# A change to a kernel

A Trainium2 kernel in Tile for eight cores. Each change is traced through the code before it is run; then its result is given, and at the end why.

## The inputs

From the reference program:

~~~python
D_MODEL = 2048
BATCH = 1
SEQ = 512
DEPTH = 1
DEC_BATCH = 1
DEC_SEQ = 256
PAST_LEN = 128
MIX_WIDTH = D_MODEL
ATTN_HEAD_DIM = 128
ATTN_WIDTH = MIX_WIDTH // 2
ATTN_HEADS = ATTN_WIDTH // ATTN_HEAD_DIM
DILATED_PATTERNS = ((128, 1), (512, 4), (2048, 16))
ATTN_BLOCK = 64
DN_KEY_DIM = 128
DN_VAL_DIM = 128
DN_VAL_WIDTH = MIX_WIDTH - ATTN_WIDTH
DN_HEADS = DN_VAL_WIDTH // DN_VAL_DIM
DN_KEY_WIDTH = DN_HEADS * DN_KEY_DIM
DN_CONV_CH = 2 * DN_KEY_WIDTH + DN_VAL_WIDTH
CONV_WIDTH = 5
CHUNK = 64
N_DIR = 2
PROJ_SIZES = (ATTN_WIDTH, ATTN_WIDTH, ATTN_WIDTH, ATTN_WIDTH,
              DN_KEY_WIDTH, DN_KEY_WIDTH, DN_VAL_WIDTH, DN_VAL_WIDTH,
              N_DIR * DN_HEADS, N_DIR * DN_HEADS)
PROJ_WIDTH = sum(PROJ_SIZES)
NORM_EPS = 1e-6
NEG_BIG = -1e30
kernel_name = 'hybrid_dilated_attn_gated_deltanet_encoder'
_drawn_inputs = setup_float32
def setup_float32(seed: int = 0) -> dict:
    key = jax.random.key(0)
    ks = jax.random.split(key, 11)
    f32 = jnp.float32
    x_prompt = jax.random.normal(ks[0], (BATCH, SEQ, D_MODEL), f32)
    x_sample = jax.random.normal(ks[1], (DEC_BATCH, DEC_SEQ, D_MODEL), f32)
    norm_in_gain = 1.0 + 0.02 * jax.random.normal(ks[2], (DEPTH, D_MODEL), f32)
    w_in = jax.random.normal(ks[3], (DEPTH, D_MODEL, PROJ_WIDTH), f32) * (D_MODEL ** -0.5)
    conv_w = jax.random.normal(ks[4], (DEPTH, CONV_WIDTH, DN_CONV_CH), f32) * (CONV_WIDTH ** -0.5)
    a_log = jnp.log(jax.random.uniform(ks[5], (DEPTH, N_DIR, DN_HEADS), f32, minval=1.0, maxval=16.0))
    dt = jnp.exp(jax.random.uniform(ks[6], (DEPTH, N_DIR, DN_HEADS), f32,
                                    minval=float(np.log(1e-3)), maxval=float(np.log(1e-1))))
    dt_bias = dt + jnp.log(-jnp.expm1(-dt))
    delta_norm_gain = 1.0 + 0.02 * jax.random.normal(ks[7], (DEPTH, DN_VAL_DIM), f32)
    w_out = jax.random.normal(ks[8], (DEPTH, MIX_WIDTH, D_MODEL), f32) * (MIX_WIDTH ** -0.5)
    final_norm_gain = 1.0 + 0.02 * jax.random.normal(ks[9], (D_MODEL,), f32)
    return {'x_prompt': x_prompt, 'x_sample': x_sample, 'norm_in_gain': norm_in_gain, 'w_in': w_in,
            'conv_w': conv_w, 'a_log': a_log, 'dt_bias': dt_bias, 'delta_norm_gain': delta_norm_gain,
            'w_out': w_out, 'final_norm_gain': final_norm_gain}
def setup_float32(seed=0):
    import zlib
    import numpy as np
    out = dict(_drawn_inputs(seed))
    spreads = {}
    factors = {'norm_in_gain': 4.217, 'delta_norm_gain': 6.963, 'final_norm_gain': 2.786}
    for name, (base, spread) in spreads.items():
        noise = np.random.default_rng([zlib.crc32(name.encode()), seed]).standard_normal(out[name].shape)
        drawn = base * np.exp(spread * noise) if base else spread * noise
        out[name] = jnp.asarray(drawn.astype(out[name].dtype))
    for name, factor in factors.items():
        out[name] = (out[name] * factor).astype(out[name].dtype)
    return out
def setup_inputs():
    return {k: jnp.asarray(v).astype(jnp.bfloat16) for k, v in setup_float32(0).items()}
~~~

## The kernel

This version passes the check below.

~~~python
import math
import numpy as np
import concourse.bass as bass
from concourse import mybir
BF = mybir.dt.bfloat16
F32 = mybir.dt.float32
ALU = mybir.AluOpType
ACT = mybir.ActivationFunctionType
D = 2048
KT = 16
NT = 6
NINST = 12
BIG = 1e30
def input_shard_spec():
    return {}
def _np_bf16(a):
    import ml_dtypes
    return np.ascontiguousarray(a).astype(ml_dtypes.bfloat16)
def _bias_strips():
    p = np.arange(128)[:, None]
    f = np.arange(896)[None, :]
    d = np.abs(f - 384 - p)
    c = (d <= 64).astype(np.float64) + ((d % 4 == 0) & (d <= 256)) + ((d % 16 == 0) & (d <= 1024))
    strips = []
    for h in range(8):
        slope = 2.0 ** (-(h + 1))
        v = np.where(c > 0, -slope * d + np.log(np.maximum(c, 1)), -BIG) * math.sqrt(128.0)
        strips.append(v)
    return np.stack(strips).astype(np.float32)
def _merge_masks():
    p = np.arange(128)[:, None]
    f = np.arange(128)[None, :]
    out = np.zeros((2, 7, 128, 128))
    for li, b in enumerate([1, 2, 4, 8, 16, 32, 64]):
        same = (p // (2 * b)) == (f // (2 * b))
        plow = (p // b) % 2
        flow = (f // b) % 2
        out[0, li] = same & (plow == 1) & (flow == 0)
        out[1, li] = same & (plow == 0) & (flow == 1)
    return out
def kernel(tc, ins, outs):
    nc = tc.nc
    pid = nc.partition_id()
    V, S, G, PE = nc.vector, nc.scalar, nc.gpsimd, nc.tensor
    p = np.arange(128)[:, None]
    f = np.arange(128)[None, :]
    strips_d = nc.inline_tensor(_bias_strips(), name="c_strips")
    f32c = np.zeros((128, 2, 128), np.float32)
    f32c[:, 0] = np.where(p <= f, 0, -BIG)
    f32c[:, 1] = np.where(p >= f, 0, -BIG)
    f32c_d = nc.inline_tensor(f32c, name="c_f32")
    mm = _merge_masks()
    bfc = np.zeros((128, 7, 128))
    bfc[:, 0] = p == f
    bfc[:, 1] = 1.0
    bfc[:, 2] = p <= f
    bfc[:, 3] = p >= f
    bfc[:, 4] = (p // 32) == (f // 32)
    bfc[:, 5] = mm[1, 5]
    bfc[:, 6] = mm[0, 5]
    bfc_d = nc.inline_tensor(_np_bf16(bfc), name="c_bf")
    ident_d = nc.inline_tensor(_np_bf16(np.eye(128)), name="c_id")
    cmp_c = np.zeros((128, 11, 32))
    cmp_c[:, 0] = (p % 32) == f[:, :32]
    for d in range(2):
        for li in range(5):
            full = mm[d, li]
            for q in range(4):
                blk = full[q * 32:(q + 1) * 32, q * 32:(q + 1) * 32]
                cmp_c[q * 32:(q + 1) * 32, 1 + d * 5 + li] = blk.T if li == 0 else -blk
    cmp_d = nc.inline_tensor(_np_bf16(cmp_c), name="c_cmp")
    x_p, x_s, w_in, conv_w = ins["x_prompt"], ins["x_sample"], ins["w_in"], ins["conv_w"]
    w_out = ins["w_out"]
    def xrows(t):
        return x_p[0, t * 128:(t + 1) * 128, :] if t < 4 else x_s[0, (t - 4) * 128:(t - 3) * 128, :]
    ctx = []
    def pool(**kw):
        cm = tc.tile_pool(**kw)
        ctx.append(cm)
        return cm.__enter__()
    C = pool(name="const", bufs=1)
    X = pool(name="xw", bufs=1)
    R3 = pool(name="rot", bufs=6)
    psA = pool(name="psA", bufs=2, space=bass.MemoryType.PSUM)
    psB = pool(name="psB", bufs=3, space=bass.MemoryType.PSUM)
    psC = pool(name="psC", bufs=3, space=bass.MemoryType.PSUM)
    def bank(dtype=F32, pl=None):
        pl = pl or psB
        n = 512 if dtype == F32 else 1024
        return pl.tile([128, n], dtype, name="bk")
    wblk = {}
    G_AQ, G_AK, G_AV, G_AG, G_DQ, G_DK, G_DV, G_DG = range(8)
    SLOT = {G_DG: 0, G_AG: 4096, G_DK: 8192, G_DQ: 12288, G_DV: 16384, G_AK: 20480, G_AQ: 24576, G_AV: 28672}
    def load_w(g, q=nc.sync):
        w = X.tile([128, KT, 128], BF, name=f"w{g}", offset=SLOT[g])
        q.dma_start(out=w[:], in_=w_in[0, :, bass.ds(pid * 128 + g * 1024, 128)].rearrange("(k p) c -> p k c", p=128))
        wblk[g] = w
    def gain_w(g, eng, parts):
        n = KT // parts
        for k0 in range(0, KT, n):
            eng.tensor_tensor(wblk[g][:, k0:k0 + n, :], wblk[g][:, k0:k0 + n, :],
                              gcols[:, k0:k0 + n].unsqueeze(2).broadcast_to([128, n, 128]), op=ALU.mult)
    xT = C.tile([128, KT, 768], BF, name="xT", tag="big")
    PAIRS = ((512, x_s, 0), (0, x_p, 0), (256, x_p, 256))
    def load_xT(pi, k0=0, nk=KT):
        lo, src, r0 = PAIRS[pi]
        nc.sync.dma_start_transpose(out=xT[:, k0:k0 + nk, lo:lo + 256], in_=src[0, r0:r0 + 256, k0 * 128:(k0 + nk) * 128])
    idt = C.tile([128, 128], BF, name="idt")
    nc.sync.dma_start(out=idt[:], in_=ident_d[:, :])
    ident = idt[:]
    rows_t = C.tile([32, 128], BF, name="rows")
    nc.sync.dma_start(out=rows_t[0:16, :], in_=ins["norm_in_gain"][0, :].rearrange("(k c) -> k c", c=128))
    load_xT(0, 0, 8)
    load_w(G_DK, nc.scalar)
    load_xT(0, 8, 8)
    load_xT(1)
    wab = C.tile([128, KT, 32], BF, name="wab")
    nc.scalar.dma_start(out=wab[:], in_=w_in[0, :, 8192:8224].rearrange("(k p) c -> p k c", p=128))
    for g in range(3):
        nc.scalar.dma_start(out=rows_t[16 + g * 5:21 + g * 5, :], in_=conv_w[0, :, bass.ds(pid * 128 + g * 1024, 128)])
    nc.scalar.dma_start(out=rows_t[31:32, :], in_=ins["delta_norm_gain"][:, :])
    load_xT(2)
    load_w(G_DV)
    bfc_t = C.tile([128, 7, 128], BF, name="bfc")
    nc.sync.dma_start(out=bfc_t[:], in_=bfc_d[:, :, :])
    al_t = C.tile([128, 2, 8], BF, name="al")
    nc.sync.dma_start(out=al_t[:], in_=ins["a_log"][0:1, :, :].broadcast_to([128, 2, 8]))
    dt_t = C.tile([128, 2, 8], BF, name="dt")
    nc.sync.dma_start(out=dt_t[:], in_=ins["dt_bias"][0:1, :, :].broadcast_to([128, 2, 8]))
    f32c_t = C.tile([128, 2, 128], F32, name="f32c")
    nc.sync.dma_start(out=f32c_t[:], in_=f32c_d[:, :, :])
    load_w(G_DQ)
    cmp_t = C.tile([128, 11, 32], BF, name="cmp")
    nc.sync.dma_start(out=cmp_t[:], in_=cmp_d[:, :, :])
    for g in (G_AK, G_AQ, G_AV):
        load_w(g)
    strip = C.tile([128, 896], F32, name="strip")
    nc.sync.dma_start(out=strip[:], in_=strips_d[bass.ds(pid, 1), :, :].rearrange("o p f -> p (o f)"))
    for g in (G_AG, G_DG):
        load_w(g)
    xres = C.tile([128, NT, 256], BF, name="xres")
    nc.sync.dma_start(out=xres[:, 0:4, :], in_=x_p[0, :, bass.ds(pid * 256, 256)].rearrange("(t p) c -> p t c", p=128))
    nc.sync.dma_start(out=xres[:, 4:6, :], in_=x_s[0, :, bass.ds(pid * 256, 256)].rearrange("(t p) c -> p t c", p=128))
    fgain = C.tile([128, 256], BF, name="fgain")
    nc.sync.dma_start(out=fgain[:], in_=ins["final_norm_gain"][bass.ds(pid * 256, 256)].unsqueeze(0).broadcast_to([128, 256]))
    wo = X.tile([128, KT, 256], BF, name="wo", offset=8192)
    nc.sync.dma_start(out=wo[:], in_=w_out[0, :, bass.ds(pid * 256, 256)].rearrange("(k p) c -> p k c", p=128))
    pw = C.tile([128, 1], F32, name="pw")
    G.memset(pw[:], -0.5)
    ones_t = C.tile([128, 1], BF, name="ones_t")
    G.memset(ones_t[:], 1.0)
    Ze = C.tile([128, NINST, 128], BF, name="Ze")
    Xe = C.tile([128, NINST, 128], BF, name="Xe")
    Ye = C.tile([128, NINST, 128], BF, name="Ye")
    G.memset(Ze[:], 0.0)
    G.memset(Xe[:], 0.0)
    G.memset(Ye[:], 0.0)
    def rsqrt_cols(out, in_, n):
        G.tensor_tensor(out, in_, pw[:].broadcast_to([128, n]), op=ALU.pow)
    def flat(ap):
        return ap.rearrange("p a b -> p (a b)")
    def hilo(col, n):
        hl = R3.tile([128, 2, n], BF, name=f"hl{n}")
        V.tensor_copy(hl[:, 0, :], col)
        V.tensor_tensor(hl[:, 1, :], col, hl[:, 0, :], op=ALU.subtract)
        return hl
    def row_bcast(ps, col, n):
        hl = hilo(col, n)
        for i in range(n):
            for h in range(2):
                PE.matmul(ps[:, i * 128:(i + 1) * 128], lhsT=hl[:, h, i:i + 1].broadcast_to([128, 128]), rhs=ident,
                          start=(h == 0), stop=(h == 1))
    last_act = {}
    def act_after(inst, *keys):
        for k in keys:
            for prev in last_act.get(k, []):
                tc.add_manual_dep(inst.ins, prev.ins.name,
                                  mybir.DependencyInfo(mybir.DependencyClass.NoSync, mybir.DependencyReason.DATA),
                                  reason="table order")
        return inst
    def act_mark(key, inst):
        last_act.setdefault(key, []).append(inst)
        return inst
    rstd = C.tile([128, NT], F32, name="rstd")
    rowb = C.tile([128, 768], F32, name="rowb")
    cols = C.tile([128, 32], F32, name="cols")
    gcols = cols[:, 0:16]
    wb = psA.tile([128, 512], F32, name="bk")
    for i in range(22):
        PE.matmul(wb[:], lhsT=Ze[:, 0, :], rhs=Ze[:, 0:4, :].rearrange("p a b -> p (a b)"), start=True, stop=True)
    bkc = bank(BF)
    PE.transpose(bkc[:, 0:16], rows_t[0:16, :], ident[0:16, 0:16])
    V.tensor_copy(cols[:, 0:16], bkc[:, 0:16])
    gain_w(G_DK, V, 2)
    sqx = {}
    def ssq_square(pi):
        lo = PAIRS[pi][0]
        for kh in range(2):
            sq = R3.tile([128, 8, 256], BF, name="sqx", tag="r4")
            xs = xT[:, kh * 8:(kh + 1) * 8, lo:lo + 256]
            if kh:
                V.tensor_tensor(sq[:], xs, xs, op=ALU.mult)
            else:
                S.activation(sq[:], xs, ACT.Square)
            sqx[(pi, kh)] = sq
    def ssq_mm(pi):
        t0 = PAIRS[pi][0] // 128
        bs = bank(F32, psC)
        for ti in range(2):
            for k in range(KT):
                PE.matmul(bs[:, ti:ti + 1], lhsT=sqx[(pi, k // 8)][:, k % 8, ti * 128:(ti + 1) * 128], rhs=ones_t[:],
                          start=(k == 0), stop=(k == KT - 1))
        ms = R3.tile([128, 2], F32, name="ms")
        V.tensor_scalar(ms[:], bs[:, 0:2], 1.0 / D, 1e-6, op0=ALU.mult, op1=ALU.add)
        rsqrt_cols(rstd[:, t0:t0 + 2], ms[:], 2)
    def rowb_mm(pi):
        lo = PAIRS[pi][0]
        br = bank(F32, psC)
        row_bcast(br, rstd[:, lo // 128:lo // 128 + 2], 2)
        S.copy(rowb[:, lo:lo + 256], br[:, 0:256])
    WIDE = ((512, 256), (0, 512))
    def project(g, evac, order=WIDE):
        for lo, n in order:
            b = bank(F32, psA)
            for k in range(KT):
                PE.matmul(b[:, 0:n], lhsT=wblk[g][:, k, :], rhs=xT[:, k, lo:lo + n], start=(k == 0), stop=(k == KT - 1))
            evac(b[:, 0:n], lo, n)
    PADW = 512 + 4 + 256 + 4
    conv2 = {}
    cin = {}
    def conv_proj(gi, g, order=WIDE, defer=False):
        buf = C.tile([128, PADW], BF, name=f"cin{gi}")
        cin[gi] = buf
        G.memset(buf[:, 0:2], 0.0)
        G.memset(buf[:, 514:518], 0.0)
        G.memset(buf[:, 774:776], 0.0)
        def ev(ps, lo, n):
            off = 518 if lo == 512 else 2 + lo
            V.tensor_tensor(buf[:, off:off + n], ps, rowb[:, lo:lo + n], op=ALU.mult)
        for o in order:
            held = []
            project(g, lambda ps, lo, n: held.append((ps, lo, n)), (o,))
            if defer:
                yield
            ev(*held[0])
            yield
    def conv_act(gi, lo, n, *after, pl=None):
        if gi not in conv2:
            conv2[gi] = C.tile([128, 768], BF, name=f"cv{gi}")
        o, buf = conv2[gi], cin[gi]
        off = 0 if lo == 0 else 516
        b = bank(F32, pl)
        for tap in range(5):
            PE.matmul(b[:, 0:n], lhsT=diag[:, gi * 5 + tap, :], rhs=buf[:, off + tap:off + tap + n],
                      start=(tap == 0), stop=(tap == 4))
        th = R3.tile([128, 512], F32, name="th", tag="r4")
        act_mark(f"tanh{gi}", act_after(S.activation(th[:, 0:n], b[:, 0:n], ACT.Tanh, scale=0.5), *after))
        V.scalar_tensor_tensor(o[:, lo:lo + n], th[:, 0:n], 1.0, b[:, 0:n], op0=ALU.add, op1=ALU.mult)
    wsel = C.tile([128, KT, 4], BF, name="wsel")
    ab = C.tile([128, NT, 4], F32, name="ab")
    babs = bank(F32, psB)
    def ab_pair(t0):
        for t in (t0, t0 + 1):
            for k in range(KT):
                PE.matmul(babs[:, t * 4:(t + 1) * 4], lhsT=xT[:, k, t * 128:(t + 1) * 128], rhs=wsel[:, k, :],
                          start=(k == 0), stop=(k == KT - 1))
    kproj = conv_proj(1, G_DK, ((512, 256), (0, 256), (256, 256)), True)
    V.tensor_copy(wsel[:], wab[:, :, bass.ds(pid, 25)][:, :, 0:25:8])
    V.tensor_tensor(wsel[:], wsel[:], gcols.unsqueeze(2).broadcast_to([128, KT, 4]), op=ALU.mult)
    for pi in range(3):
        ssq_square(pi)
    def warm(n):
        for _ in range(n):
            PE.matmul(wb[:], lhsT=Ze[:, 0, :], rhs=Ze[:, 0:4, :].rearrange("p a b -> p (a b)"), start=True, stop=True)
    man = tc.manual_schedule(engines={mybir.EngineType.PE})
    man.__enter__()
    next(kproj)
    ssq_mm(0)
    warm(4)
    rowb_mm(0)
    next(kproj)
    next(kproj)
    ssq_mm(1)
    bkc2 = bank(BF)
    PE.transpose(bkc2[:, 0:32], rows_t[:, :], ident[0:32, 0:32])
    V.tensor_copy(cols[:, 16:32], bkc2[:, 16:32])
    ab_pair(4)
    ab_pair(0)
    rowb_mm(1)
    next(kproj)
    next(kproj)
    ssq_mm(2)
    ab_pair(2)
    dngain = C.tile([128, 1], F32, name="dngain")
    V.tensor_scalar(dngain[:], cols[:, 31:32], 0.5, None, op0=ALU.mult)
    diag = C.tile([128, 15, 128], BF, name="diag", tag="d4")
    for j in (5, 6, 7, 8, 9):
        V.tensor_scalar(diag[:, j, :], ident, cols[:, 16 + j:17 + j], None, op0=ALU.mult)
    rowb_mm(2)
    next(kproj)
    for j in (10, 11, 12, 13, 14, 0, 1, 2, 3, 4):
        V.tensor_scalar(diag[:, j, :], ident, cols[:, 16 + j:17 + j], None, op0=ALU.mult)
    for g in (G_DV, G_DQ, G_AK, G_AQ, G_AV, G_AG, G_DG):
        gain_w(g, G, 4)
    aqT = C.tile([128, 768], BF, name="aqT")
    akT = C.tile([128, 768], BF, name="akT")
    vtok = C.tile([128, NT, 128], BF, name="vtok")
    sdg = C.tile([128, 768], BF, name="sdg")
    sag = C.tile([128, 768], BF, name="sag")
    mixA = C.tile([128, 768], BF, name="mixA")
    mixD = C.tile([128, 768], BF, name="mixD")
    finished = set()
    def row_ev(dst):
        return lambda ps, lo, n: V.tensor_tensor(dst[:, lo:lo + n], ps, rowb[:, lo:lo + n], op=ALU.mult)
    def cin_ev(gi):
        buf = C.tile([128, PADW], BF, name=f"cin{gi}")
        cin[gi] = buf
        G.memset(buf[:, 0:2], 0.0)
        G.memset(buf[:, 514:518], 0.0)
        G.memset(buf[:, 774:776], 0.0)
        def ev(ps, lo, n):
            off = 518 if lo == 512 else 2 + lo
            V.tensor_tensor(buf[:, off:off + n], ps, rowb[:, lo:lo + n], op=ALU.mult)
        return ev
    def gate_ev(dst):
        def ev(ps, lo, n):
            gp = R3.tile([128, 512], F32, name="gp", tag="r4")
            V.tensor_tensor(gp[:, 0:n], ps, rowb[:, lo:lo + n], op=ALU.mult)
            th = R3.tile([128, 512], F32, name="th", tag="r4")
            act_after(S.activation(th[:, 0:n], gp[:, 0:n], ACT.Tanh, scale=0.5), "ln")
            V.scalar_tensor_tensor(dst[:, lo:lo + n], th[:, 0:n], 1.0, gp[:, 0:n], op0=ALU.add, op1=ALU.mult)
        return ev
    def background():
        for g, ev in ((G_DV, cin_ev(2)), (G_DQ, cin_ev(0)), (G_AK, row_ev(akT)), (G_AQ, row_ev(aqT)), (G_AV, None),
                      (G_AG, gate_ev(sag)), (G_DG, gate_ev(sdg))):
            if ev is None:
                for t0, n in ((4, 2), (0, 4)):
                    b = bank(F32, psA)
                    for i in range(n):
                        for k in range(KT):
                            PE.matmul(b[:, i * 128:(i + 1) * 128], lhsT=xT[:, k, (t0 + i) * 128:(t0 + i + 1) * 128],
                                      rhs=wblk[g][:, k, :], start=(k == 0), stop=(k == KT - 1))
                            yield 0.066
                    for i in range(n):
                        S.activation(vtok[:, t0 + i, :], b[:, i * 128:(i + 1) * 128], ACT.Copy, scale=rstd[:, t0 + i:t0 + i + 1])
            else:
                for lo, n in WIDE:
                    b = bank(F32, psA)
                    for k in range(KT):
                        PE.matmul(b[:, 0:n], lhsT=wblk[g][:, k, :], rhs=xT[:, k, lo:lo + n], start=(k == 0), stop=(k == KT - 1))
                        if k < KT - 1:
                            yield n / 1950.0
                    ev(b[:, 0:n], lo, n)
                    yield n / 1950.0
            finished.add(g)
    bg = background()
    side_box = [None, None, 0.0]
    side_done = set()
    def side_step():
        side_box[2] = 0.0
        side_box[1] = next(side_box[0], "end")
    def side_ready():
        return side_box[0] is not None and side_box[1] != "end" and (side_box[1] is None or side_box[1] in finished)
    def fill(us):
        while us > 0:
            if side_ready() and side_box[2] >= 1.2:
                side_step()
                us -= 0.3
                continue
            c = next(bg, None)
            if c is None:
                if not side_ready():
                    return
                side_step()
                us -= 0.6
                continue
            us -= c
            side_box[2] += c
    def need(tag):
        while tag not in side_done:
            if side_ready():
                side_step()
                if tag not in side_done:
                    fill(0.5)
            else:
                if next(bg, None) is None:
                    raise RuntimeError(tag)
    knT = C.tile([128, 768], BF, name="knT")
    for lo, n in WIDE:
        conv_act(1, lo, n)
    fill(0.5)
    kbr = {}
    V.tensor_tensor(ab[:], babs[:, 0:NT * 4].rearrange("p (t c) -> p t c", c=4),
                    rstd[:].unsqueeze(2).broadcast_to([128, NT, 4]), op=ALU.mult)
    abv = ab[:].rearrange("p t c -> p c t")
    z = C.tile([128, 4, NT], F32, name="z")
    alc = C.tile([128, 2], F32, name="alc")
    V.tensor_copy(alc[:], al_t[:, :, bass.ds(pid, 1)].rearrange("p a b -> p (a b)"))
    dtc = C.tile([128, 2], F32, name="dtc")
    V.tensor_copy(dtc[:], dt_t[:, :, bass.ds(pid, 1)].rearrange("p a b -> p (a b)"))
    V.tensor_scalar(z[:, 0:2, :], abv[:, 0:2, :], -1.0, None, op0=ALU.mult)
    V.tensor_tensor(z[:, 2:4, :], abv[:, 2:4, :], dtc[:].unsqueeze(2).broadcast_to([128, 2, NT]), op=ALU.add)
    nz = C.tile([128, 4, NT], F32, name="nz")
    V.tensor_scalar(nz[:], z[:], -1.0, None, op0=ALU.mult)
    V.tensor_tensor(nz[:], nz[:], z[:], op=ALU.min)
    act_mark("preln", S.activation(nz[:], nz[:], ACT.Exp))
    act_mark("preln", S.activation(alc[:], alc[:], ACT.Exp))
    i_ln = S.activation(nz[:], nz[:], ACT.Ln, bias=1.0)
    act_mark("ln", act_after(i_ln, "preln", "tanh1"))
    V.scalar_tensor_tensor(z[:], z[:], 0.0, nz[:], op0=ALU.max, op1=ALU.add)
    V.tensor_scalar(alc[:], alc[:], -1.0, None, op0=ALU.mult)
    gg = C.tile([128, 2, NT], F32, name="gg")
    V.tensor_tensor(gg[:], z[:, 2:4, :], alc[:].unsqueeze(2).broadcast_to([128, 2, NT]), op=ALU.mult)
    ghl = C.tile([128, 2, 2, NT], BF, name="ghl")
    V.tensor_copy(ghl[:, 0], gg[:])
    V.tensor_tensor(ghl[:, 1], gg[:], ghl[:, 0], op=ALU.subtract)
    def knorm_ssq(lo, n):
        nt = n // 128
        sqk = R3.tile([128, 512], BF, name="sqk", tag="r2")
        S.activation(sqk[:, 0:n], conv2[1][:, lo:lo + n], ACT.Square)
        bq = bank()
        for i in range(nt):
            PE.matmul(bq[:, i:i + 1], lhsT=sqk[:, i * 128:(i + 1) * 128], rhs=ones_t[:], start=True, stop=True)
        kn = R3.tile([128, 4], F32, name="kn")
        V.tensor_scalar(kn[:, 0:nt], bq[:, 0:nt], 4e-6, None, op0=ALU.add)
        kr = R3.tile([128, 4], F32, name="kr")
        rsqrt_cols(kr[:, 0:nt], kn[:, 0:nt], nt)
        kbr[lo] = kr
    def knorm_apply(lo, n):
        br = bank()
        row_bcast(br, kbr[lo][:, 0:n // 128], n // 128)
        V.tensor_tensor(knT[:, lo:lo + n], conv2[1][:, lo:lo + n], br[:, 0:n], op=ALU.mult)
    gccol = C.tile([128, 2, NT], F32, name="gccol")
    gcb = C.tile([128, 2, NT], F32, name="gcb")
    gcrow = C.tile([128, 2, NT, 128], F32, name="gcrow")
    ET = C.tile([128, 2, NT, 128], BF, name="ET", tag="et3")
    def decay(d):
        lm = bfc_t[:, 2 + d, :]
        b = bank()
        for h in range(2):
            PE.matmul(b[:, 0:NT], lhsT=lm, rhs=ghl[:, h, d, :], start=(h == 0), stop=(h == 1))
        V.tensor_copy(gccol[:, d, :], b[:, 0:NT])
        V.tensor_tensor(gcb[:, d, :], gccol[:, d, :], z[:, d, :], op=ALU.add)
        for t0, n in ((4, 2), (0, 4)):
            b = bank()
            for i in range(n):
                for h in range(2):
                    PE.matmul(b[:, i * 128:(i + 1) * 128], lhsT=ghl[:, h, d, t0 + i:t0 + i + 1].broadcast_to([128, 128]),
                              rhs=lm, start=(h == 0), stop=(h == 1))
            S.copy(gcrow[:, d, t0:t0 + n, :].rearrange("p a b -> p (a b)"), b[:, 0:n * 128])
        ex = R3.tile([128, NT, 128], F32, name="ex", tag="r4")
        for t in (4, 5, 0, 1, 2, 3):
            V.scalar_tensor_tensor(ex[:, t, :], gcrow[:, d, t, :], gcb[:, d, t:t + 1], f32c_t[:, d, :],
                                   op0=ALU.subtract, op1=ALU.add)
        act_after(S.activation(ET[:, d], ex[:], ACT.Exp), "ln")
    knorm_ssq(512, 256)
    fill(0.5)
    knorm_ssq(0, 512)
    fill(0.5)
    decay(0)
    knorm_apply(512, 256)
    knorm_apply(0, 512)
    decay(1)
    fill(0.8)
    M = C.tile([128, 2, NT, 128], BF, name="M", tag="a3")
    for t0, n in ((4, 2), (0, 4)):
        bkk = bank()
        for i in range(n):
            sl = slice((t0 + i) * 128, (t0 + i + 1) * 128)
            PE.matmul(bkk[:, i * 128:(i + 1) * 128], lhsT=knT[:, sl], rhs=knT[:, sl], start=True, stop=True)
        for d in range(2):
            V.tensor_tensor(M[:, d, t0:t0 + n, :], ET[:, d, t0:t0 + n, :],
                            bkk[:, 0:n * 128].rearrange("p (a b) -> p a b", b=128), op=ALU.mult)
    Mv = M[:].rearrange("p d t f -> p (d t) f")
    Mb = C.tile([128, NINST, 128], BF, name="Mb", tag="mbu")
    M32 = C.tile([128, NINST, 128], BF, name="M32", tag="m32")
    egc = C.tile([128, 2, NT], F32, name="egc")
    kdec = C.tile([128, 2, NT], F32, name="kdec")
    egl = C.tile([128, 2, NT], F32, name="egl")
    ktok = C.tile([128, NT, 128], BF, name="ktok")
    dvtok = C.tile([128, NT, 128], BF, name="dvtok")
    def to_tok(src, dst, scale, pl=None):
        b = bank(BF, pl)
        for t in range(NT):
            PE.transpose(b[:, t * 128:(t + 1) * 128], src[:, t * 128:(t + 1) * 128], ident)
        S.activation(dst[:].rearrange("p a b -> p (a b)"), b[:, 0:768], ACT.Copy, scale=scale)
    runs = ((0, 5, 1), (1, 4, 1), (0, 1, 3), (1, 0, 3))
    def inst(d, t):
        return d * 6 + t
    kg = C.tile([128, NINST, 128], BF, name="kg")
    Kd = C.tile([128, NINST, 128], BF, name="Kd")
    def kd_kg():
        act_after(S.activation(egc[:], gccol[:], ACT.Exp), "ln")
        gl = C.tile([128, 2, NT], F32, name="gl")
        V.tensor_copy(gl[:, 0, :], gcrow[:, 0, :, 127])
        V.tensor_copy(gl[:, 1, :], gcrow[:, 1, :, 0])
        V.tensor_tensor(kdec[:], gl[:], gcb[:], op=ALU.subtract)
        act_after(S.activation(kdec[:], kdec[:], ACT.Exp), "ln")
        act_after(S.activation(egl[:], gl[:], ACT.Exp), "ln")
        for d, t0, n in runs:
            for t in range(t0, t0 + n):
                S.activation(kg[:, inst(d, t), :], ktok[:, t, :], ACT.Copy, scale=egc[:, d, t:t + 1])
        for d, ts in ((0, (4, 0, 1, 2)), (1, (5, 1, 2, 3))):
            for t in ts:
                V.tensor_scalar(Kd[:, inst(d, t), :], ktok[:, t, :], kdec[:, d, t:t + 1], None, op0=ALU.mult)
    cqk = {}
    sqq = C.tile([128, 768], BF, name="sqq")
    qrow = C.tile([128, 2, NT, 128], BF, name="qrow", tag="q3")
    qe = C.tile([128, 2, 768], BF, name="qe")
    inT = C.tile([128, 2, NT, 128], BF, name="inT")
    def side():
        yield G_DV
        for lo, n in WIDE:
            conv_act(2, lo, n, "ln", pl=psC)
            yield None
        to_tok(conv2[2], dvtok, 0.5, psC)
        side_done.add("v")
        yield G_DQ
        for lo, n in WIDE:
            conv_act(0, lo, n, "ln", pl=psC)
            yield None
        q2 = conv2[0]
        act_after(S.activation(qrow[:], gcrow[:], ACT.Exp), "ln")
        for t0, n in ((4, 2), (0, 4)):
            bqk = bank(F32, psC)
            for i in range(n):
                sl = slice((t0 + i) * 128, (t0 + i + 1) * 128)
                PE.matmul(bqk[:, i * 128:(i + 1) * 128], lhsT=knT[:, sl], rhs=q2[:, sl], start=True, stop=True)
            for d in range(2):
                V.tensor_tensor(inT[:, d, t0:t0 + n, :], ET[:, d, t0:t0 + n, :],
                                bqk[:, 0:n * 128].rearrange("p (a b) -> p a b", b=128), op=ALU.mult)
            yield None
        S.activation(sqq[:], q2[:], ACT.Square, scale=0.128)
        for d in range(2):
            V.tensor_tensor(qe[:, d, :], q2[:], qrow[:, d].rearrange("p a b -> p (a b)"), op=ALU.mult)
        side_done.add("q")
        yield G_AQ
        for sq_ in SEQS:
            for _ in softmax(*sq_):
                yield None
        side_done.add("sm")
        yield G_AG
        for sq_ in SEQS:
            attn_out(*sq_)
            yield None
        side_done.add("attn")
    SEQS = (((4, 5), 512, 256), ((0, 1, 2, 3), 0, 512))
    PTs = {}
    def softmax(tiles, base, slen):
        nk = slen // 128
        PT = C.tile([128, nk, slen], BF, name=f"PT{base}", tag=("d4" if base == 0 else "PT1"))
        PTs[base] = PT
        held = {}
        def front(qi):
            t = tiles[qi]
            b = bank(F32, psC)
            PE.matmul(b[:, 0:slen], lhsT=aqT[:, t * 128:(t + 1) * 128], rhs=akT[:, base:base + slen], start=True, stop=True)
            s = R3.tile([128, 512], F32, name="s", tag="r4")
            mx = R3.tile([128, 1], F32, name="mx")
            off = 384 - 128 * qi
            V.tensor_tensor_reduce(out=s[:, 0:slen], in0=b[:, 0:slen], in1=strip[:, off:off + slen], op0=ALU.add, op1=ALU.max,
                                   scale=128.0 ** -0.5, scalar=-3e38, accum_out=mx[:])
            V.tensor_scalar(mx[:], mx[:], -1.0, None, op0=ALU.mult)
            pr = R3.tile([128, 512], BF, name="pr", tag="r2")
            l = R3.tile([128, 1], F32, name="l")
            act_after(S.activation(pr[:, 0:slen], s[:, 0:slen], ACT.Exp, bias=mx[:], accum_out=l[:]), "ln")
            V.reciprocal(l[:], l[:])
            V.tensor_scalar(pr[:, 0:slen], pr[:, 0:slen], l[:], 0.5, op0=ALU.mult, op1=ALU.mult)
            held[qi] = pr
        def back(qi):
            b = bank(BF, psC)
            for kt in range(nk):
                PE.transpose(b[:, kt * 128:(kt + 1) * 128], held[qi][:, kt * 128:(kt + 1) * 128], ident)
            S.copy(PT[:, :, qi * 128:(qi + 1) * 128], b[:, 0:slen].rearrange("p (a b) -> p a b", b=128))
        for qi in range(len(tiles) + 1):
            if qi < len(tiles):
                front(qi)
                yield
            if qi:
                back(qi - 1)
                yield
    def attn_out(tiles, base, slen):
        nk = slen // 128
        b = bank()
        for kt in range(nk):
            PE.matmul(b[:, 0:slen], lhsT=vtok[:, tiles[kt], :], rhs=PTs[base][:, kt, :], start=(kt == 0), stop=(kt == nk - 1))
        V.tensor_tensor(mixA[:, base:base + slen], b[:, 0:slen], sag[:, base:base + slen], op=ALU.mult)
    def q32(q):
        return slice(q * 32, (q + 1) * 32)
    def vtrans(dst, src):
        V.transpose(flat(dst[:]), flat(src[:]))
    def expand(dst, src, plan):
        for q, ds_, on_act in plan:
            (S.copy if on_act else V.tensor_copy)(dst[q32(q), ds_, q32(q)], src[q32(q), ds_, :])
    ALLI = slice(0, NINST)
    FULLPLAN = ((0, ALLI, False), (1, ALLI, True), (2, ALLI, False), (3, ALLI, False))
    mc = C.tile([128, NINST, 32], BF, name="mc")
    for q in range(4):
        ps = q32(q)
        V.tensor_tensor(mc[ps].rearrange("p (d t) f -> p d t f", d=2), M[ps, :, :, q32(q)],
                        cmp_t[ps, 1:11:5, :].unsqueeze(2).broadcast_to([32, 2, 6, 32]), op=ALU.mult)
    Zc = C.tile([128, NINST, 32], BF, name="Zc0")
    Xc = C.tile([128, NINST, 32], BF, name="Xc0")
    V.tensor_tensor(Zc[:], cmp_t[:, 0:1, :].broadcast_to([128, NINST, 32]), mc[:], op=ALU.subtract)
    for d in range(2):
        (G if d else V).tensor_tensor(Mb[:, d * 6:(d + 1) * 6, :], Mv[:, d * 6:(d + 1) * 6, :],
                                      bfc_t[:, 4:5, :].broadcast_to([128, 6, 128]), op=ALU.mult)
    vtrans(Xc, Zc)
    expand(Ze, Zc, FULLPLAN)
    for d in range(2):
        G.tensor_tensor(M32[:, d * 6:(d + 1) * 6, :], Mv[:, d * 6:(d + 1) * 6, :],
                        bfc_t[:, 5 + d:6 + d, :].broadcast_to([128, 6, 128]), op=ALU.mult)
    side_box[0] = side()
    side_step()
    fill(4.5)
    for li in range(1, 5):
        if li == 1:
            to_tok(knT, ktok, 1.0)
        if li == 2:
            kd_kg()
        b = bank()
        for i in range(NINST):
            PE.matmul(b[:, i * 32:(i + 1) * 32], lhsT=Mb[:, i, :], rhs=Xc[:, i, :], start=True, stop=True)
        fill(0.7)
        Yc = R3.tile([128, NINST, 32], BF, name="Yc", tag="r2")
        V.tensor_tensor(Yc[:].rearrange("p (d t) f -> p d t f", d=2), b[:, 0:384].rearrange("p (d t f) -> p d t f", d=2, f=32),
                        cmp_t[:, 1 + li:7 + li:5, :].unsqueeze(2).broadcast_to([128, 2, 6, 32]), op=ALU.mult)
        b2 = bank()
        PE.matmul(b2[:, 0:384], lhsT=ident, rhs=flat(Xc[:]), start=True, stop=False)
        for i in range(NINST):
            PE.matmul(b2[:, i * 32:(i + 1) * 32], lhsT=Ze[:, i, :], rhs=Yc[:, i, :], start=False, stop=(i == NINST - 1))
        Xn = C.tile([128, NINST, 32], BF, name=f"Xc{li}")
        S.copy(flat(Xn[:]), b2[:, 0:384])
        Xc = Xn
        Zc = C.tile([128, NINST, 32], BF, name=f"Zc{li}")
        vtrans(Zc, Xc)
        expand(Ze, Zc, FULLPLAN)
        fill(1.8)
    DI = (slice(0, 6), slice(6, 12))
    expand(Xe, Xc, ((0, DI[0], True), (1, DI[0], False), (2, DI[1], True), (3, DI[1], False)))
    HI32 = (((1, 0), (3, 2)), ((0, 1), (2, 3)))
    b = bank()
    for i in range(NINST):
        PE.matmul(b[:, i * 32:(i + 1) * 32], lhsT=M32[:, i, :], rhs=Xc[:, i, :], start=True, stop=True)
    bv = b[:, 0:384].rearrange("p (i f) -> p i f", f=32)
    Yc = R3.tile([128, NINST, 32], BF, name="Yc", tag="r2")
    V.tensor_copy(flat(Yc[:]), b[:, 0:384])
    for d in range(2):
        for j, (hi, lo) in enumerate(HI32[d]):
            (V.tensor_copy if j else S.copy)(Ye[q32(hi), DI[d], q32(lo)], bv[q32(hi), DI[d], :])
    fill(0.8)
    b2 = bank()
    b3 = bank()
    for i in range(NINST):
        PE.matmul(b2[:, i * 32:(i + 1) * 32], lhsT=Ze[:, i, :], rhs=Yc[:, i, :], start=True, stop=True)
    for i in range(NINST):
        PE.matmul(b3[:, i * 32:(i + 1) * 32], lhsT=Ye[:, i, :], rhs=Zc[:, i, :], start=True, stop=True)
    b2v = b2[:, 0:384].rearrange("p (i f) -> p i f", f=32)
    b3v = b3[:, 0:384].rearrange("p (i f) -> p i f", f=32)
    for d in range(2):
        hi, lo = HI32[d][d]
        V.tensor_scalar(Xe[q32(hi), DI[d], q32(lo)], b2v[q32(hi), DI[d], :], -1.0, None, op0=ALU.mult)
    for d in range(2):
        for j, (hi, lo) in enumerate(HI32[d]):
            dst, src = Ze[q32(lo), DI[d], q32(hi)], b3v[q32(lo), DI[d], :]
            if j:
                V.tensor_scalar(dst, src, -1.0, None, op0=ALU.mult)
            else:
                S.activation(dst, src, ACT.Copy, scale=-1.0)
    fill(1.0)
    H64 = (slice(0, 64), slice(64, 128))
    for d in range(2):
        lo, hi = H64[d], H64[1 - d]
        b = bank()
        for i in range(6):
            PE.matmul(b[:, i * 64:(i + 1) * 64], lhsT=Mv[lo, d * 6 + i, :], rhs=Xe[lo, d * 6 + i, lo], start=True, stop=True)
        (V.tensor_copy if d else S.copy)(Ye[hi, DI[d], lo], b[hi, 0:384].rearrange("p (i f) -> p i f", f=64))
    fill(0.7)
    for d in range(2):
        lo, hi = H64[d], H64[1 - d]
        b2 = bank()
        for i in range(6):
            PE.matmul(b2[:, i * 64:(i + 1) * 64], lhsT=Ye[hi, d * 6 + i, :], rhs=Ze[hi, d * 6 + i, hi], start=True, stop=True)
        src = b2[lo, 0:384].rearrange("p (i f) -> p i f", f=64)
        if d:
            V.tensor_scalar(Ze[lo, DI[d], hi], src, -1.0, None, op0=ALU.mult)
        else:
            S.activation(Ze[lo, DI[d], hi], src, ACT.Copy, scale=-1.0)
    Zf = Ze
    groups = ((4, 2), (10, 2), (0, 4), (6, 4))
    need("v")
    U = C.tile([128, NINST, 128], BF, name="U", tag="mbu")
    W = C.tile([128, NINST, 128], BF, name="W", tag="m32")
    for i0, n in groups:
        d, t0 = i0 // 6, i0 % 6
        b = bank()
        for i in range(n):
            PE.matmul(b[:, i * 128:(i + 1) * 128], lhsT=Zf[:, i0 + i, :], rhs=dvtok[:, t0 + i, :], start=True, stop=True)
        (S.copy if d else V.tensor_copy)(flat(U[:, i0:i0 + n, :]), b[:, 0:n * 128])
    for d, t0, n in runs:
        b = bank()
        for i in range(n):
            PE.matmul(b[:, i * 128:(i + 1) * 128], lhsT=Zf[:, inst(d, t0) + i, :], rhs=kg[:, inst(d, t0) + i, :], start=True, stop=True)
        (V.tensor_copy if d else S.copy)(flat(W[:, inst(d, t0):inst(d, t0) + n, :]), b[:, 0:n * 128])
    fill(1.0)
    MT = C.tile([128, NINST, 128], BF, name="MT", tag="x64")
    for d, ts in ((0, (1, 2)), (1, (2, 1))):
        for t in ts:
            i = inst(d, t)
            b = bank()
            PE.matmul(b[:, 0:128], lhsT=W[:, i, :], rhs=Kd[:, i, :], start=True, stop=True)
            V.scalar_tensor_tensor(MT[:, i, :], ident, egl[:, d, t:t + 1], b[:, 0:128], op0=ALU.mult, op1=ALU.subtract)
    fill(0.8)
    St = {}
    chains = [(0, (4, 5)), (1, (5, 4)), (0, (0, 1, 2, 3)), (1, (3, 2, 1, 0))]
    for n in range(3):
        for d, seq in chains:
            if n >= len(seq) - 1:
                continue
            t = seq[n]
            i = inst(d, t)
            prev = St.get((d, t))
            b = bank()
            PE.matmul(b[:, 0:128], lhsT=Kd[:, i, :], rhs=U[:, i, :], start=True, stop=(prev is None))
            if prev is not None:
                PE.matmul(b[:, 0:128], lhsT=MT[:, i, :], rhs=prev[:], start=False, stop=True)
            st = C.tile([128, 128], BF, name=f"St{d}_{seq[n + 1]}")
            (V.tensor_copy if d else S.copy)(st[:], b[:, 0:128])
            St[(d, seq[n + 1])] = st
        fill(0.7)
    need("q")
    QeT = C.tile([128, NINST, 128], BF, name="QeT", tag="et3")
    for d, t0, n in runs:
        b = bank()
        for i in range(n):
            PE.matmul(b[:, i * 128:(i + 1) * 128], lhsT=W[:, inst(d, t0) + i, :], rhs=inT[:, d, t0 + i, :], start=True, stop=True)
        V.tensor_tensor(flat(QeT[:, inst(d, t0):inst(d, t0) + n, :]), qe[:, d, t0 * 128:(t0 + n) * 128], b[:, 0:n * 128], op=ALU.subtract)
    oT = C.tile([128, 768], F32, name="oT", tag="oT")
    orow = C.tile([128, 768], F32, name="orow", tag="orow")
    def dn_out(tiles, base, slen):
        nt = len(tiles)
        b = bank()
        for n, t in enumerate(tiles):
            o = b[:, n * 128:(n + 1) * 128]
            ops = []
            for d in range(2):
                i = inst(d, t)
                ops.append((U[:, i, :], inT[:, d, t, :]))
                if (d, t) in St:
                    ops.append((St[(d, t)][:], QeT[:, i, :]))
            for m, (l_, r_) in enumerate(ops):
                PE.matmul(o, lhsT=l_, rhs=r_, start=(m == 0), stop=(m == len(ops) - 1))
        sq = R3.tile([128, 512], BF, name="osq", tag="r2")
        S.activation(sq[:, 0:slen], b[:, 0:slen], ACT.Square)
        V.tensor_scalar(oT[:, base:base + slen], b[:, 0:slen], dngain[:], None, op0=ALU.mult)
        yield
        b2 = bank()
        for n, t in enumerate(tiles):
            PE.matmul(b2[:, n:n + 1], lhsT=sq[:, n * 128:(n + 1) * 128], rhs=ones_t[:], start=True, stop=False)
            PE.matmul(b2[:, n:n + 1], lhsT=sqq[:, t * 128:(t + 1) * 128], rhs=ones_t[:], start=False, stop=True)
        om = R3.tile([128, 4], F32, name="om")
        V.tensor_scalar(om[:, 0:nt], b2[:, 0:nt], 1.0 / 128, 128 * 4e-12, op0=ALU.mult, op1=ALU.add)
        orr = R3.tile([128, 4], F32, name="orr")
        rsqrt_cols(orr[:, 0:nt], om[:, 0:nt], nt)
        yield
        br = bank()
        row_bcast(br, orr[:, 0:nt], nt)
        V.tensor_tensor(orow[:, base:base + slen], oT[:, base:base + slen], br[:, 0:slen], op=ALU.mult)
        yield
    for g_ in (dn_out(*SEQS[0]), dn_out(*SEQS[1])):
        for _ in g_:
            fill(1.2)
    need("attn")
    while G_DG not in finished:
        fill(0.5)
    for _, base, slen in SEQS:
        V.tensor_tensor(mixD[:, base:base + slen], orow[:, base:base + slen], sdg[:, base:base + slen], op=ALU.mult)
    allA = X.tile([128, 8, 768], BF, name="allA", offset=16384)
    allDp = X.tile([128, 8, 512], BF, name="allDp", offset=28672)
    allDs = X.tile([128, 8, 256], BF, name="allDs", offset=36864)
    grp = [list(range(8))]
    with tc.collective(replica_groups=grp, shared_outs=[allA[:], allDp[:], allDs[:]], sems=3) as cc:
        for j, (dst, src) in enumerate(((allA, mixA[:]), (allDs, mixD[:, 512:768]), (allDp, mixD[:, 0:512]))):
            inc = cc.remote_dma_broadcast_einops(dst[:], src, remote_sem=cc.sems[j], repeat="R p f -> S p R f")
            cc.wait_inc(cc.sems[j], inc, acquire=[dst[:]])
    pieces = ((4, 5), (0, 1), (2,), (3,))
    ylen = [len(tl) * 258 for tl in pieces]
    ybig = C.tile([128, 8 * sum(ylen)], BF, name="ybig", tag="big")
    yall = [ybig[:, 8 * sum(ylen[:i]):8 * sum(ylen[:i + 1])].rearrange("p (r f) -> p r f", r=8) for i in range(len(pieces))]
    ysend = [C.tile([128, n], BF, name=f"ysend{i}") for i, n in enumerate(ylen)]
    yssq = C.tile([128, NT], F32, name="yssq")
    acc = {t: bank(F32, pl) for t, pl in zip((4, 5, 0, 1, 2, 3), (psA, psA, psB, psB, psB, psC))}
    for tiles in pieces:
        for t in tiles:
            for k in range(8):
                PE.matmul(acc[t][:, 0:256], lhsT=allA[:, k, t * 128:(t + 1) * 128], rhs=wo[:, k, :], start=(k == 0), stop=False)
    with tc.collective(replica_groups=grp, shared_outs=yall, sems=len(pieces)) as cc:
        for pi, tiles in enumerate(pieces):
            m = len(tiles)
            for ti, t in enumerate(tiles):
                b = acc[t][:, 0:256]
                for k in range(8):
                    l_ = allDs[:, k, (t - 4) * 128:(t - 3) * 128] if t >= 4 else allDp[:, k, t * 128:(t + 1) * 128]
                    PE.matmul(b, lhsT=l_, rhs=wo[:, 8 + k, :], start=False, stop=(k == 7))
                y = R3.tile([128, 256], F32, name="y", tag="r2")
                V.tensor_tensor(y[:], b, xres[:, t, :], op=ALU.add)
                jk = R3.tile([128, 256], BF, name="jk", tag="r2")
                S.activation(jk[:], y[:], ACT.Square, accum_out=yssq[:, t:t + 1])
                V.tensor_tensor(ysend[pi][:, ti * 256:(ti + 1) * 256], y[:], fgain[:], op=ALU.mult)
                hi = ysend[pi][:, m * 256 + ti:m * 256 + ti + 1]
                V.tensor_copy(hi, yssq[:, t:t + 1])
                V.tensor_tensor(ysend[pi][:, m * 257 + ti:m * 257 + ti + 1], yssq[:, t:t + 1], hi, op=ALU.subtract)
            inc = cc.remote_dma_broadcast_einops(yall[pi], ysend[pi][:], remote_sem=cc.sems[pi], repeat="R p f -> S p R f")
            cc.wait_inc(cc.sems[pi], inc, acquire=[yall[pi]])
    man.__exit__(None, None, None)
    for pi, tiles in enumerate(pieces):
        ya = yall[pi]
        m = len(tiles)
        tot = R3.tile([128, 2], F32, name="tot")
        V.tensor_reduce(tot[:, 0:m], ya[:, :, m * 256:m * 258].rearrange("p r (h t) -> p t h r", t=m), axis=mybir.AxisListType.XY, op=ALU.add)
        V.tensor_scalar(tot[:, 0:m], tot[:, 0:m], 1.0 / D, 1e-6, op0=ALU.mult, op1=ALU.add)
        rf = R3.tile([128, 2], F32, name="rf")
        rsqrt_cols(rf[:, 0:m], tot[:, 0:m], m)
        for ti, t in enumerate(tiles):
            yo = R3.tile([128, 8, 256], BF, name="yo", tag="r4")
            V.tensor_scalar(yo[:], ya[:, :, ti * 256:(ti + 1) * 256], rf[:, ti:ti + 1], None, op0=ALU.mult)
            dst = outs[0][0, t * 128:(t + 1) * 128, :] if t < 4 else outs[1][0, (t - 4) * 128:(t - 3) * 128, :]
            nc.sync.dma_start(out=dst, in_=yo[:].rearrange("p a b -> p (a b)"))
    for cm in reversed(ctx):
        cm.__exit__(None, None, None)
~~~

## The check

Each version is built for the chip and then run in the instruction-level simulator with its race detector on. The run must end, and the outputs must be finite and agree with the reference within bounds. A version can fail by a data race, a semaphore race, a deadlock, NaN or inf, wrong values, a read of memory that it has not written, or a refusal by the build. The simulator fills memory that was never written with NaN and refuses most reads of bytes that still belong to an earlier tile. Tile gives a tile its slot at its first write; tiles of one tag take their slots in the order in which the code first writes them, while other ready work may be reordered; a deadlock over slots is found when the kernel is built.

## Change 1, to the kernel above

~~~diff
--- before.py
+++ after.py
@@ -2,6 +2,12 @@
 import numpy as np
 import concourse.bass as bass
 from concourse import mybir
+from concourse.libnrt import (
+    TRN2_NUM_CORES_PER_NODE,
+    PhysicalAddress,
+    get_dma_mask_from_physical,
+    logical_to_physical_core_id,
+)
 BF = mybir.dt.bfloat16
 F32 = mybir.dt.float32
 ALU = mybir.AluOpType
@@ -11,6 +17,11 @@
 NT = 6
 NINST = 12
 BIG = 1e30
+def _node_alike():
+    n = TRN2_NUM_CORES_PER_NODE
+    return all(logical_to_physical_core_id(c, 0, trn_type="TRN2") == logical_to_physical_core_id(c, 1, trn_type="TRN2")
+               for c in range(n))
+SWN = TRN2_NUM_CORES_PER_NODE * (1 if _node_alike() else 4)
 def input_shard_spec():
     return {}
 def _np_bf16(a):
@@ -80,6 +91,7 @@
         return cm.__enter__()
     C = pool(name="const", bufs=1)
     X = pool(name="xw", bufs=1)
+    YX = pool(name="yx", bufs=1)
     R3 = pool(name="rot", bufs=6)
     psA = pool(name="psA", bufs=2, space=bass.MemoryType.PSUM)
     psB = pool(name="psB", bufs=3, space=bass.MemoryType.PSUM)
@@ -150,8 +162,8 @@
     ones_t = C.tile([128, 1], BF, name="ones_t")
     G.memset(ones_t[:], 1.0)
     Ze = C.tile([128, NINST, 128], BF, name="Ze")
-    Xe = C.tile([128, NINST, 128], BF, name="Xe")
-    Ye = C.tile([128, NINST, 128], BF, name="Ye")
+    Xe = YX.tile([128, NINST, 128], BF, name="Xe", offset=9216)
+    Ye = YX.tile([128, NINST, 128], BF, name="Ye", offset=12288)
     G.memset(Ze[:], 0.0)
     G.memset(Xe[:], 0.0)
     G.memset(Ye[:], 0.0)
@@ -229,7 +241,7 @@
     conv2 = {}
     cin = {}
     def conv_proj(gi, g, order=WIDE, defer=False):
-        buf = C.tile([128, PADW], BF, name=f"cin{gi}")
+        buf = YX.tile([128, PADW], BF, name=f"cin{gi}", offset=18432 + gi * 1568)
         cin[gi] = buf
         G.memset(buf[:, 0:2], 0.0)
         G.memset(buf[:, 514:518], 0.0)
@@ -246,7 +258,7 @@
             yield
     def conv_act(gi, lo, n, *after, pl=None):
         if gi not in conv2:
-            conv2[gi] = C.tile([128, 768], BF, name=f"cv{gi}")
+            conv2[gi] = YX.tile([128, 768], BF, name="cv1", offset=23136) if gi == 1 else C.tile([128, 768], BF, name=f"cv{gi}")
         o, buf = conv2[gi], cin[gi]
         off = 0 if lo == 0 else 516
         b = bank(F32, pl)
@@ -313,7 +325,7 @@
     def row_ev(dst):
         return lambda ps, lo, n: V.tensor_tensor(dst[:, lo:lo + n], ps, rowb[:, lo:lo + n], op=ALU.mult)
     def cin_ev(gi):
-        buf = C.tile([128, PADW], BF, name=f"cin{gi}")
+        buf = YX.tile([128, PADW], BF, name=f"cin{gi}", offset=18432 + gi * 1568)
         cin[gi] = buf
         G.memset(buf[:, 0:2], 0.0)
         G.memset(buf[:, 514:518], 0.0)
@@ -432,7 +444,7 @@
         V.tensor_tensor(knT[:, lo:lo + n], conv2[1][:, lo:lo + n], br[:, 0:n], op=ALU.mult)
     gccol = C.tile([128, 2, NT], F32, name="gccol")
     gcb = C.tile([128, 2, NT], F32, name="gcb")
-    gcrow = C.tile([128, 2, NT, 128], F32, name="gcrow")
+    gcrow = YX.tile([128, 2, NT, 128], F32, name="gcrow", offset=0)
     ET = C.tile([128, 2, NT, 128], BF, name="ET", tag="et3")
     def decay(d):
         lm = bfc_t[:, 2 + d, :]
@@ -462,7 +474,7 @@
     knorm_apply(0, 512)
     decay(1)
     fill(0.8)
-    M = C.tile([128, 2, NT, 128], BF, name="M", tag="a3")
+    M = YX.tile([128, 2, NT, 128], BF, name="M", offset=15360)
     for t0, n in ((4, 2), (0, 4)):
         bkk = bank()
         for i in range(n):
@@ -505,7 +517,7 @@
                 V.tensor_scalar(Kd[:, inst(d, t), :], ktok[:, t, :], kdec[:, d, t:t + 1], None, op0=ALU.mult)
     cqk = {}
     sqq = C.tile([128, 768], BF, name="sqq")
-    qrow = C.tile([128, 2, NT, 128], BF, name="qrow", tag="q3")
+    qrow = YX.tile([128, 2, NT, 128], BF, name="qrow", offset=6144)
     qe = C.tile([128, 2, 768], BF, name="qe")
     inT = C.tile([128, 2, NT, 128], BF, name="inT")
     def side():
@@ -785,8 +797,10 @@
             cc.wait_inc(cc.sems[j], inc, acquire=[dst[:]])
     pieces = ((4, 5), (0, 1), (2,), (3,))
     ylen = [len(tl) * 258 for tl in pieces]
-    ybig = C.tile([128, 8 * sum(ylen)], BF, name="ybig", tag="big")
+    ybig = YX.tile([128, 8 * sum(ylen)], BF, name="ybig", offset=0)
     yall = [ybig[:, 8 * sum(ylen[:i]):8 * sum(ylen[:i + 1])].rearrange("p (r f) -> p r f", r=8) for i in range(len(pieces))]
+    for ya in yall:
+        G.memset(ya, 0.0)
     ysend = [C.tile([128, n], BF, name=f"ysend{i}") for i, n in enumerate(ylen)]
     yssq = C.tile([128, NT], F32, name="yssq")
     acc = {t: bank(F32, pl) for t, pl in zip((4, 5, 0, 1, 2, 3), (psA, psA, psB, psB, psB, psC))}
@@ -810,8 +824,20 @@
                 hi = ysend[pi][:, m * 256 + ti:m * 256 + ti + 1]
                 V.tensor_copy(hi, yssq[:, t:t + 1])
                 V.tensor_tensor(ysend[pi][:, m * 257 + ti:m * 257 + ti + 1], yssq[:, t:t + 1], hi, op=ALU.subtract)
-            inc = cc.remote_dma_broadcast_einops(yall[pi], ysend[pi][:], remote_sem=cc.sems[pi], repeat="R p f -> S p R f")
-            cc.wait_inc(cc.sems[pi], inc, acquire=[yall[pi]])
+            for arm in tc.SwitchCoreId([mybir.EngineType.Pool], n=SWN):
+                rank = arm.logical % 8
+                dst_phys = logical_to_physical_core_id(arm.logical - rank, arm.node_id_4, trn_type="TRN2")
+                to = PhysicalAddress.from_phys(dst_phys)
+                cc.remote_dma_fused([bass.RemoteDMATransfer(
+                    dma_engine_mask=get_dma_mask_from_physical(arm.pa.phys, dst_phys),
+                    srcs=[ysend[pi][:]],
+                    dsts=[bass.Dst(yall[pi][:, rank, :], rid=to.rid, pnc=to.pnc, write_sem=cc.sems[pi].sem)],
+                    alu_op=bass.HOSTGEN_ALU_COPY)])
+                if rank == 0:
+                    n_eng = sum(bin(get_dma_mask_from_physical(
+                        logical_to_physical_core_id(arm.logical + r, arm.node_id_4, trn_type="TRN2"), dst_phys)).count("1")
+                        for r in range(8))
+                    cc.wait_inc(cc.sems[pi], n_eng, acquire=[yall[pi]])
     man.__exit__(None, None, None)
     for pi, tiles in enumerate(pieces):
         ya = yall[pi]
~~~

### Trace

1. Hunks in order.
 - Imports of `concourse.libnrt` names, plus `_node_alike` and `SWN`, used as the arm count.
 - New pool `YX`, bufs=1.
 - `Xe`, `Ye`, `cin{gi}` (two sites), `cv1`, `gcrow`, `M`, `qrow` move from `C` to fixed offsets in `YX`.
 - `ybig` leaves tag "big" (shared with `xT`) for `YX` offset 0, and gets four Pool memsets.
 - The final broadcast becomes a per-core switch on Pool. Each core sends its piece only to the rank-0 core of its group of eight, and only rank 0 waits.

2. Do the fixed-offset tiles overlap while alive?
 - `gcrow` is 2·6·128·4 = 6144 B, at 0–6144. `qrow` is 2·6·128·2 = 3072 B, at 6144–9216.
 - `Xe` is 9216–12288, `Ye` 12288–15360, `M` 15360–18432.
 - `cin0` is 776·2 = 1552 B, at 18432–19984. `cin1` is 20000–21552, `cin2` 21568–23120, `cv1` 23136–24672.
 - Every pair is disjoint. `ybig` is 8·(516+516+258+258) = 12384 elements, so 24768 B, at 0–24768. It lies over all nine by intent.

3. Space: does `C` plus `YX` grow?
 - `YX` adds 24768 B.
 - `C` loses Xe, Ye, M and qrow (12288), gcrow (6144), the three cin (4656, or 4704 padded) and cv1 (1536). That is 24624 to 24672 B.
 - Tag "big" also shrinks from max(24576, 24768) to 24576, another 192 B.
 - The net is between −48 and −96 B, so a kernel that fitted still fits.

4. Tags: did a moved tile share a slot with something left behind?
 - `M` had "a3" and `qrow` had "q3"; no other printed tile uses either.
 - `U` and `W` use "mbu" and "m32", `QeT` uses "et3", and `PT0` uses "d4" with `diag`; all are unchanged.
 - `conv_act` makes `cv1` once, guarded by `if gi not in conv2`. `cin1` is made only by `conv_proj(1, ...)`, `cin2` and `cin0` only by `cin_ev`. Each offset gets one tile before `ybig`.

5. First writers: `Xe` and `Ye` keep `G.memset(...)`. `cin` pads are memset and its bodies filled by `ev`. `gcrow` is filled by `S.copy` for t 4–5 and 0–3, for both d. `M` and `qrow` are written whole before use. No moved buffer is read before it is written under its new name.

6. Can the `ybig` memset come before the last use of an old occupant?
 - Last uses: `cin` in the `conv_act` matmuls; `cv1` in `knorm_apply`; `gcrow` in `kd_kg` and the `qrow` activation; `qrow` in the `qe` product; `M` in the H64 matmuls through `Mv`; `Xe` there too; `Ye` in the next H64 loop.
 - All stand in the code before `ybig = YX.tile(...)`, and `need("q")` and `need("attn")` drain the side generator first. Tile releases each tile after all its accessors, so the memset waits for them.
 - No old occupant waits on something after the memset, so there is no slot cycle. `X` already lays `wo` over released weight tiles with the same `offset=` form.

7. Memset legality: Pool writes SBUF, bf16, contiguous views such as [128, 8, 516]. The four views partition all 12384 elements. The Trainium skill's GPSIMD page forbids that engine only PSUM, and this is SBUF.

8. Could a peer's data land in rank 0's `ybig` and then be zeroed? The memsets precede `with tc.collective(..., shared_outs=yall, ...)`, which names the same bytes, so they are the collective's earlier local access. Peers wait for the collective's ready signals. Rank 0's ready signal therefore follows its memset and the release of the old tiles. The handshake body is not printed, but these lines declare the full range.

9. Sends by hand.
 - Piece 0, m=2: `ysend[0]` is [128, 516]; the destination `yall[0][:, rank, :]` is [128, 516] within [128, 8, 516]. Rank 0 lands at elements 0–515, rank 7 at 3612–4127.
 - Piece 2, m=1: 258 elements; rank 3 lands at 774–1031 of its view. Piece 3 has the same form.
 - The reader takes `m*256:m*258` for sums and `ti*256` for values, which matches the old "S p R f" layout.
 - `ysend[pi]` is written by Vector before the arm, and Tile orders the Pool send after it. Each `ysend{i}` has its own tile and is not rewritten.

10. Is the destination right? `rank = arm.logical % 8`, `dst_phys` from `arm.logical - rank`: for logical 5, rank 5, destination logical 0; for logical 0, itself. Each arm is selected by core, so constants such as `rank` are correct there. `SWN` covers a node, or four nodes when the mappings differ, using `arm.node_id_4`.

11. Does the wait equal the increments? Rank 0's arm sums set bits of `get_dma_mask_from_physical(src, dst_phys)` for r = 0..7, itself included. Each sender uses that same function with the same pair for `dma_engine_mask`. The Trainium skill's DMA page says each participating engine's last descriptor is a strongly ordered +1 landing after that engine's data. The sum is thus the full total, and a smaller subset cannot satisfy it. Each piece has its own `cc.sems[pi]`, so pieces do not fill each other's counts. Whether the fused call posts exactly one per mask bit is not printed.

12. Many rank-0 arms call `wait_inc` on the same semaphore at build time. Only one arm runs per core, and logical 0 comes first, so even a running total in the builder would give it the plain count.

13. Deadlock? Rank 0's Pool waits for piece 0 inside the switch before sending piece 1, but has already sent its own piece 0. Ranks 1–7 never wait for pieces and send on. PE and Vector work for later pieces needs no Pool result. No cycle.

14. What do ranks 1–7 read afterwards? Nobody writes their `yall`, so the reader sees memset zeros: `tot` = 1e-6, `rf` = 1000, `yo` = 0. This is finite, initialised and unraced. Their own output tensors then hold zeros; rank 0 holds the full result. Whether every core's copy is compared is not in the printed lines. The memsets exist to keep those copies defined, and the full answer sits on core 0. This stays as the F risk.

15. On rank 0 the `acquire=[yall[pi]]` inside the arm orders the later `V.tensor_reduce` and scaling after the wait, since the switch is scheduled as one unit. A low early count is excluded by step 11.

16. Weighing: offsets are disjoint, space is neutral, and counts come from the same mask function. The open points are zero outputs on ranks 1–7 if compared, then the per-engine increment assumption. The riskiest new access is the remote write into rank 0's `ybig` over bytes just zeroed, closed by `shared_outs=yall` after the memsets. The forecast is a pass, with wrong values the chief alternative.

Verdict before the run: it passes the check (chance of passing: 72 in 100).

### Result

The version passed the check.

## Why change 1 passed

A near version read memory that it had not written, or went out of bounds:

~~~text
concourse.bass_interp.WorkerFailure: Worker process crashed during simulation: 2 (exit code 1), 3 (exit code 1), 4 (exit code 1), 5 (exit code 1), 6 (exit code 1)
Worker 2 raised RuntimeError: Attempt to read data for sbuf tensor ybig_1740 (id: 181) accessed memory that's potentially conflicting with
- xT_119 (line 114, id: 6)
(The other workers' errors are in this exception's `raised`, and on stderr.)
~~~

From that version to this one (the hunks that bear on the fault; 8 others are left out):

~~~diff
--- before.py
+++ after.py
@@ -797,6 +798,8 @@
     pieces = ((4, 5), (0, 1), (2,), (3,))
     ylen = [len(tl) * 258 for tl in pieces]
-    ybig = C.tile([128, 8 * sum(ylen)], BF, name="ybig", tag="big")
+    ybig = YX.tile([128, 8 * sum(ylen)], BF, name="ybig", offset=0)
     yall = [ybig[:, 8 * sum(ylen[:i]):8 * sum(ylen[:i + 1])].rearrange("p (r f) -> p r f", r=8) for i in range(len(pieces))]
+    for ya in yall:
+        G.memset(ya, 0.0)
     ysend = [C.tile([128, n], BF, name=f"ysend{i}") for i, n in enumerate(ylen)]
     yssq = C.tile([128, NT], F32, name="yssq")
~~~

After the join every core runs `V.tensor_reduce(tot[:, 0:m], ya[...])` and `V.tensor_scalar(yo[:], ya[...])`. The switch sends each piece only to the core with rank 0, so on ranks 1 to 7 no remote write reaches `yall`. Before change 1 the broadcast wrote it on every core.

`G.memset(ya, 0.0)` keeps this right. The four views are 8·516, 8·516, 8·258 and 8·258 elements, all 12384 of `ybig`, so those ranks read written zeros. The near version lacked the memset and kept `ybig` in tag "big" with `xT`. Its message says the read of `ybig` conflicts with `xT`, the slot's earlier tile. The workers it names, 2 to 6, are cores 1 to 5 and do not include core 0; cores 6 and 7, which by the code read the same unwritten bytes, are not named either.

The rule is the checker's, stated under "The check": never-written memory is NaN, and most reads of bytes that still belong to an earlier tile are refused. By the code the memset alone supplies the write. The move to `YX` would only change the earlier owner to `gcrow`, `M` and the others. Memset without the move, and move without the memset, were not run.

On rank 0 the memset stands before the collective that lists `yall` in `shared_outs`, and `cc.wait_inc(..., acquire=[yall[pi]])` holds the readers.

On a chip. No chip run of this version is shown, and a pass in the simulator leaves that open.

The trace in hindsight. The forecast was right. Step 14 decided it: no sender writes `yall` on ranks 1 to 7, and the memsets define it.

Step 13 is false: "Rank 0's Pool waits for piece 0 inside the switch before sending piece 1". `wait_inc` by default only declares the count and holds no engine; the readers wait.

Step 15 gives a false reason, "since the switch is scheduled as one unit". A dependent after the join waits for the largest count over the arms, and the join pads the other arms up to it. That also covers ranks 1 to 7 at the kernel's end, which no step examined. So "only rank 0 waits" in step 1 and "Ranks 1–7 never wait for pieces" in step 13 are inexact: the readers on those ranks wait for the same largest count, which the padding meets without any arrival.

Step 12 guessed about running totals; step 8 leaned on an unprinted handshake. The recounted sizes in steps 2, 3 and 9 hold. The pass settles, for the simulator, the doubts of steps 11 and 14.

To carry over. When a broadcast to all cores becomes a send to one, check every later read of the receive buffer on the cores that no longer receive. Unless the read is kept off those cores, most such reads need every byte written to that tile first, as the local memset does here, all the more if the tile takes over another tile's slot.
